# A change to a kernel

A Trainium2 kernel in Tile for eight cores. Each change is traced through the code before it is run; then its result is given, and at the end why.

## The inputs

From the reference program:

~~~python
D_MODEL = 1024
BATCH = 1
SEQ = 2048
DEPTH = 1
GDN_HEAD_DIM = 128
GDN_WIDTH = D_MODEL // 2
GDN_HEADS = GDN_WIDTH // GDN_HEAD_DIM
GDN_CONV = 4
CHUNK = 64
SC_WIDTH = D_MODEL - GDN_WIDTH
SC_GROUPS = 8
SC_CONV = 3
MIX_WIDTH = GDN_WIDTH + SC_WIDTH
IN_COLS = 4 * GDN_WIDTH + 2 * GDN_HEADS + 3 * SC_WIDTH
N_MEM = 256
XATTN_HEADS = 4
XATTN_HEAD_DIM = D_MODEL // XATTN_HEADS
D_FF = ((8 * D_MODEL + 3 * 256 - 1) // (3 * 256)) * 256
EPS = 1e-6
kernel_name = "hybrid_gdn_shortconv_memxattn_block"
_drawn_inputs = setup_float32
def setup_float32(seed: int = 0) -> dict:
    key = jax.random.key(0)
    ks = jax.random.split(key, 24)
    f32 = jnp.float32
    L = DEPTH
    def dense(k, fan_in, shape):
        return jax.random.normal(k, shape, f32) * (fan_in ** -0.5)
    def gain(k, n):
        return 1.0 + 0.02 * jax.random.normal(k, (L, n), f32)
    dt = jnp.exp(jax.random.uniform(ks[5], (L, GDN_HEADS), f32, np.log(1e-3), np.log(1e-1)))
    return {
        "x": jax.random.normal(ks[0], (BATCH, SEQ, D_MODEL), f32),
        "mem": jax.random.normal(ks[1], (BATCH, N_MEM, D_MODEL), f32),
        "norm_mix_g": gain(ks[2], D_MODEL),
        "w_in": dense(ks[3], D_MODEL, (L, D_MODEL, IN_COLS)),
        "conv_qkv_w": dense(ks[4], GDN_CONV, (L, GDN_CONV, 3 * GDN_WIDTH)),
        "a_log": jnp.log(jax.random.uniform(ks[6], (L, GDN_HEADS), f32, 1.0, 16.0)),
        "dt_bias": dt + jnp.log(-jnp.expm1(-dt)),
        "gdn_norm_g": gain(ks[7], GDN_HEAD_DIM),
        "conv_sc_w": dense(ks[8], SC_CONV, (L, SC_CONV, SC_WIDTH)),
        "sc_norm_g": gain(ks[9], SC_WIDTH),
        "w_out": dense(ks[10], MIX_WIDTH, (L, MIX_WIDTH, D_MODEL)),
        "norm_x_g": gain(ks[11], D_MODEL),
        "norm_mem_g": gain(ks[12], D_MODEL),
        "w_xq": dense(ks[13], D_MODEL, (L, D_MODEL, D_MODEL)),
        "w_xk": dense(ks[14], D_MODEL, (L, D_MODEL, D_MODEL)),
        "w_xv": dense(ks[15], D_MODEL, (L, D_MODEL, D_MODEL)),
        "w_xo": dense(ks[16], D_MODEL, (L, D_MODEL, D_MODEL)),
        "norm_ffn_g": gain(ks[17], D_MODEL),
        "w_gate": dense(ks[18], D_MODEL, (L, D_MODEL, D_FF)),
        "w_up": dense(ks[19], D_MODEL, (L, D_MODEL, D_FF)),
        "w_down": dense(ks[20], D_FF, (L, D_FF, D_MODEL)),
        "norm_final_g": 1.0 + 0.02 * jax.random.normal(ks[21], (D_MODEL,), f32),
    }
def setup_float32(seed=0):
    import zlib
    import numpy as np
    out = dict(_drawn_inputs(seed))
    spreads = {}
    factors = {'gdn_norm_g': 7.845,
     'sc_norm_g': 4.825,
     'norm_x_g': 8.0,
     'norm_mem_g': 8.0,
     'norm_ffn_g': 4.748,
     'norm_final_g': 2.747}
    for name, (base, spread) in spreads.items():
        noise = np.random.default_rng([zlib.crc32(name.encode()), seed]).standard_normal(out[name].shape)
        drawn = base * np.exp(spread * noise) if base else spread * noise
        out[name] = __import__('jax').numpy.asarray(drawn.astype(out[name].dtype))
    for name, factor in factors.items():
        out[name] = (out[name] * factor).astype(out[name].dtype)
    return out
def setup_inputs():
    return {k: jnp.asarray(v).astype(jnp.bfloat16) for k, v in setup_float32(0).items()}
~~~

## The kernel

This version passes the check below. Parts that the changes do not touch are left out, as marked.

~~~python
import numpy as np
import ml_dtypes
import concourse.bass as bass
import concourse.tile as tile
from concourse import mybir
from concourse.libnrt import PhysicalAddress, get_dma_mask_from_physical, logical_to_physical_core_id
BF = mybir.dt.bfloat16
F32 = mybir.dt.float32
HF = mybir.dt.float16
AF = mybir.ActivationFunctionType
OP = mybir.AluOpType
AX = mybir.AxisListType
GROUPS = [list(range(8))]
EPS = 1e-6
LEVELS = (2, 4, 8, 16, 32, 64)
def input_shard_spec():
    ab = ("core_a", "core_b")
    return {
        "mem": (None, "hbm", None),
        "w_xq": (None, None, ab),
        "w_xk": (None, None, ab),
        "w_xv": (None, None, ab),
        "w_xo": (None, ab, None),
    }
def _constants():
# ... lines 26 to 28 left out
    c["htab"] = np.tile(np.array([[0.0] + [1.0] * 7]), (128, 1))
# ... lines 30 to 33 left out
    def blk(bs):
        b = i // bs
        return (b[:, None] // 2 == b[None, :] // 2) & (b[:, None] % 2 == 1) & (b[None, :] % 2 == 0)
# ... lines 37 to 47 left out
def kernel(tc, ins, outs):
    nc = tc.nc
    PE, ACT, DVE, POOL, SP = nc.tensor, nc.scalar, nc.vector, nc.gpsimd, nc.sync
    out = outs[0]
    pid = nc.partition_id()
    SIG_SET, LOG_SET, SILU_SET = "sigmoid_and_others", "natural_log_exp_and_others", "silu_and_others"
    TABLED = (AF.Exp, AF.Ln, AF.Sigmoid, AF.Silu)
    phase = {"load": None, "uses": []}
    def order(later, earlier):
        tc.add_manual_dep(later.ins, earlier.ins.name,
                          mybir.DependencyInfo(mybir.DependencyClass.NoSync, mybir.DependencyReason.DATA),
                          reason="table order")
    def act_phase(name):
        load = ACT.preload_act_table_set(name)
        for u in phase["uses"]:
            order(load, u)
        if phase["load"] is not None:
            order(load, phase["load"])
        phase["load"], phase["uses"] = load, []
    def act(o, i, f, **kw):
        r = ACT.activation(out=o, in_=i, func=f, **kw)
        if f in TABLED:
            order(r, phase["load"])
            phase["uses"].append(r)
        return r
    def mm(o, l, r, start, stop):
        return PE.matmul(o, l, r, start=start, stop=stop, skip_group_check=True)
    def tt(o, a, b, op, eng=None):
        return (eng or DVE).tensor_tensor(out=o, in0=a, in1=b, op=op)
    def stt(o, a, s, b, op0, op1, **kw):
        return DVE.scalar_tensor_tensor(out=o, in0=a, scalar=s, in1=b, op0=op0, op1=op1, **kw)
    def ts(o, a, s1, op0, s2=None, op1=None, eng=None):
        kw = {} if op1 is None else {"op1": op1}
        return (eng or DVE).tensor_scalar(out=o, in0=a, scalar1=s1, scalar2=s2, op0=op0, **kw)
    from contextlib import ExitStack
    with ExitStack() as es:
        es.enter_context(tc.manual_schedule(engines={mybir.EngineType.PE}))
        P = es.enter_context(tc.sbuf_pool(name="persist", bufs=1))
        WIN = es.enter_context(tc.sbuf_pool(name="win", bufs=6))
        PS = es.enter_context(tc.psum_pool(name="ps", bufs=1))
        def pst(name="mm", bufs=4, shape=(128, 512), dt=F32):
            return PS.tile(list(shape), dt, name=name, tag=name, bufs=bufs)
        early_pool = tc.sbuf_pool(name="early", bufs=1)
        E_ = early_pool.__enter__()
        scratch = P.tile([128, 16384], HF, name="scratch", tag="AB", bufs=1)
        def carve(o, n):
            return scratch[:, o:o + n]
        x = ins["x"]
        xt = P.tile([128, 2, 1024], BF, name="xt")
        xh = E_.tile([3, 1024], BF, name="xh", tag="blk", bufs=2)[:]
# ... lines 98 to 105 left out
        ctile = P.tile([128, call.shape[1]], BF, name="ctile")
# ... lines 107 to 112 left out
        rowsa = E_.tile([56, 128], BF, name="rowsa")
        rowsb = E_.tile([41, 128], BF, name="rowsb")
        pos = {}
        def row_load(tile_, base, r0, nm, n, eng):
            src = ins[nm]
            flat = src[0, :] if len(src.shape) == 2 else src[0, :, :].flatten()
            eng.dma_start(out=tile_[r0:r0 + n, :], in_=flat.rearrange("(r p) -> r p", p=128))
            pos[nm] = base + r0
# ... lines 121 to 124 left out
        def load_win(c0, eng=SP):
            t = WIN.tile([128, 8, 512], BF, name="win")
            for k2 in range(2):
                eng.dma_start(out=t[:, 4 * k2:4 * k2 + 4, :], in_=winv[:, 4 * k2:4 * k2 + 4, c0:c0 + 512])
            return t
        wab = E_.tile([128, 8, 8], BF, name="wab")
# ... lines 131 to 133 left out
        memt = E_.tile([128, 1024], BF, name="memt")
        SP.dma_start(out=memt[:], in_=ins["mem"][0, :, :])
        wqk = WIN.tile([128, 8, 512], BF, name="win")
        wvo = WIN.tile([128, 8, 512], BF, name="win")
        for nm, dst, c0 in (("w_xk", wqk, 256), ("w_xq", wqk, 0), ("w_xv", wvo, 0)):
            SP.dma_start(out=dst[:, :, c0:c0 + 256], in_=ins[nm][0, :, :].rearrange("(k p) n -> p k n", p=128))
        wo = E_.tile([128, 2, 1024], BF, name="wo")
        SP.dma_start(out=wo[:], in_=ins["w_xo"][0, :, :].rearrange("(k p) n -> p k n", p=128))
        wz, wc, wh, wb = [load_win(c0) for c0 in (1536, 2568, 3080, 2056)]
        adt = E_.tile([128, 8], BF, name="adt")
# ... lines 144 to 152 left out
        ones = P.tile([128, 128], BF, name="ones")
        DVE.memset(ones[:], 1.0)
        idh = P.tile([128, 128], HF, name="idh")
        DVE.tensor_copy(idh[:], identb)
        ident = idh[:]
        nident = P.tile([128, 128], HF, name="nident")
        triu = E_.tile([128, 128], F32, name="triu")
        onesf = E_.tile([128, 128], F32, name="onesf")
        POOL.memset(onesf[:], 1.0)
        ts(nident[:], ident, -1.0, OP.mult, eng=POOL)
        YN = []
# ... lines 164 to 171 left out
        mhalf = P.tile([128, 1], F32, name="mhalf")
        DVE.memset(mhalf[:], -0.5)
        epst = P.tile([128, 1], F32, name="epst")
        DVE.memset(epst[:], EPS)
        eps = epst[:, 0:1]
        onet = P.tile([128, 1], F32, name="onet")
# ... lines 178 to 182 left out
        vecs = P.tile([128, 97], F32, name="vecs")
        def vec(nm, j):
            return vecs[:, pos[nm] + j:pos[nm] + j + 1]
        sm = lambda n, w, dt=F32: P.tile([128, w], dt, name=n)
        junk = P.tile([128, 1024], BF, name="junk")
        junk2 = carve(13312, 1024)
        def sum_squares(src, n, name, parts=128, eng=None):
            ss = P.tile([parts, 1], F32, name="ss_" + name)
            if eng is DVE:
                stt(junk2[0:parts, 0:n], src, 1.0, src, OP.mult, OP.mult, accum_out=ss[:])
            else:
                act(junk[0:parts, 0:n], src, AF.Square, accum_out=ss[:])
            return ss
        def rstd_of(ss, n, name, parts=128):
            v = P.tile([parts, 1], F32, name="v_" + name)
            ts(v[:], ss, 1.0 / n, OP.mult, EPS, OP.add, eng=POOL)
            r = P.tile([parts, 1], F32, name="r_" + name)
            tt(r[:], v[:], mhalf[0:parts, :], OP.pow, POOL)
            return r
        def rstd_log(ss, n, name):
            l = P.tile([128, 1], F32, name="l_" + name)
            act(l[:], ss, AF.Ln, scale=1.0 / n, bias=eps)
            r = P.tile([128, 1], F32, name="r_" + name)
            act(r[:], l[:], AF.Exp, scale=-0.5)
            return r
        kdg = carve(14336, 1024).rearrange("p (m t) -> p m t", m=8)
        xnT = E_.tile([128, 8, 260], HF, name="xnT")
# ... lines 210 to 216 left out
        ss3 = E_.tile([128, 3], F32, name="ss3")
        DVE.memset(ss3[:], 1.0)
        hmask = E_.tile([128, 1], F32, name="hmask")
# ... lines 220 to 230 left out
        l3 = E_.tile([128, 3], F32, name="l3")
        act(l3[:, 0:2], ss3[:, 0:2], AF.Ln, scale=1.0 / 1024, bias=eps)
        act(l3[:, 2:3], ss3[:, 2:3], AF.Ln, scale=1.0 / 1024, bias=nb1[:, 0:1])
        r3 = E_.tile([128, 3], F32, name="r3")
        act(r3[:], l3[:], AF.Exp, scale=-0.5)
        dg = []
        for t in range(2):
            d = P.tile([128, 128], HF, name="dg%d" % t)
            ts(d[:], ident, r3[:, 2 * t:2 * t + 1], OP.mult)
            dg.append(d)
        dgh = E_.tile([3, 3], HF, name="dgh")
        stt(dgh[:], ident[0:3, 0:3], r3[0:3, 1:2], hmask[0:3, 0:1].to_broadcast([3, 3]), OP.mult, OP.mult)
        for k in range(8):
# ... lines 244 to 248 left out
            if k % 2:
                act(xnT[:, k, 0:259], pt[:, 0:259], AF.Copy, scale=g)
            else:
                ts(xnT[:, k, 0:259], pt[:, 0:259], g, OP.mult)
        pab = pst("gd", 4)
# ... lines 254 to 258 left out
        ab = E_.tile([128, 2, 8], F32, name="ab")
# ... lines 260 to 262 left out
        nabs = E_.tile([128, 2, 8], F32, name="nabs")
        stt(nabs[:], ab[:], -1.0, ab[:], OP.mult, OP.min)
        e1 = E_.tile([128, 2, 8], F32, name="e1")
        act(e1[:], nabs[:], AF.Exp)
        l1 = E_.tile([128, 2, 8], F32, name="l1")
# ... lines 268 to 271 left out
        sp_ = E_.tile([128, 2, 4], F32, name="sp_")
        stt(sp_[:], ab[:, :, 0:4], 0.0, l1[:, :, 0:4], OP.max, OP.add)
        lnb = E_.tile([128, 2, 4], F32, name="lnb")
        stt(lnb[:], ab[:, :, 4:8], 0.0, l1[:, :, 4:8], OP.min, OP.subtract)
        gneg = E_.tile([128, 2, 4], F32, name="gneg")
# ... lines 277 to 279 left out
        qk = E_.tile([128, 4, 2, 2, 128], HF, name="qk")
        vT = E_.tile([128, 4, 2, 128], HF, name="vT")
        def project_steps(win, m, c0=0, n=259):
            ps = pst("mm", 4)
            for k in range(8):
                mm(ps[:, 0:n], win[:, k, m * 128:(m + 1) * 128], xnT[:, k, c0:c0 + n], k == 0, k == 7)
                if k % 2 and k < 7:
                    yield
            return ps
        def drain(gen):
            while True:
                try:
                    next(gen)
                except StopIteration as e:
                    return e.value
        def project(win, m, dst, c0=0, n=259):
            ps = drain(project_steps(win, m, c0, n))
            if dst is not None:
                act(dst, ps[:, 0:n], AF.Copy)
            return ps
        def conv_start(win, m, wbase, ps=None):
            src = E_.tile([128, 260], F32, name="prt", bufs=4)
            if ps is None:
                ps = project(win, m, None)
            act(src[:, 0:259], ps[:, 0:259], AF.Copy)
            acc = E_.tile([128, 256], F32, name="acc", bufs=8)
            act(acc[:], ps[:, 0:256], AF.Copy, scale=vec("conv_qkv_w", wbase + m))
            return src, acc, wbase + m
        def conv_taps(st, taps=(1, 2, 3)):
            src, acc, j = st
            for tap in taps:
                stt(acc[:], src[:, tap:tap + 256], vec("conv_qkv_w", tap * 12 + j), acc[:], OP.mult, OP.add)
        def conv_sum(ps, j):
            prods = [E_.tile([128, 260], HF, name="kprt", bufs=2) if tap > 1 else E_.tile([128, 256], F32, name="acc", bufs=8)
                     for tap in range(4)]
            acc = prods[0]
            def step(i):
                tap = (0, 2, 1, 3)[i]
                act(prods[tap][:, 0:256], ps[:, tap:tap + 256], AF.Copy, scale=vec("conv_qkv_w", tap * 12 + j))
                if i == 1:
                    tt(acc[:], acc[:], prods[2][:, 0:256], OP.add, POOL)
                if i == 3:
                    tt(prods[1][:], prods[1][:], prods[3][:, 0:256], OP.add, POOL)
                    tt(acc[:], acc[:], prods[1][:], OP.add, POOL)
            for i in range(4):
                later(i // 2, partial(step, i))
            return None, acc, j
        def conv_finish(st, dst, sqs=None, eng=POOL):
            acc = st[1]
            sg = E_.tile([128, 256], F32, name="sgm", bufs=3)
            act(sg[:], acc[:], AF.Sigmoid)
            a3 = acc[:].rearrange("p (c t) -> p c t", c=2)
            s3 = sg[:].rearrange("p (c t) -> p c t", c=2)
            tt(dst, s3, a3, OP.mult, eng)
            if sqs is not None:
                sq = E_.tile([128, 2, 128], BF, name="sq", bufs=4)
                tt(sq[:], dst, dst, OP.mult, eng)
                sqs.append(sq)
        def square_sums(sqs):
            pss = pst("gd", 4)
            for m, sq in enumerate(sqs):
                for c in range(2):
                    mm(pss[:, c * 4 + m:c * 4 + m + 1], sq[:, c, :], ones[:, 0:1], True, True)
            return pss
        def split_rows(src, n, name):
            rsp = E_.tile([128, 2, n], HF, name="rsp" + name)
            ts(rsp[:, 0, :], src, 0.25, OP.mult)
            stt(rsp[:, 1, :], src, 0.25, rsp[:, 0, :], OP.mult, OP.subtract)
            return rsp
        def rows_of(rsp, n, name):
            p = pst("gd", 4, (128, 512), HF)
            PE.transpose(p[0:2 * n, 0:128], rsp[:].rearrange("p a b -> p (a b)"), ident)
            return p
        def rows_copy(p, n, name):
            RT = E_.tile([2 * n, 128], HF, name="RT" + name)
            DVE.tensor_copy(RT[:], p[0:2 * n, 0:128])
            return RT
        sqk = []
        def k_project(m):
            kprt = E_.tile([128, 260], HF, name="kprt", bufs=2)
            project(wk, m, kprt[:, 0:259])
            return kprt
        def k_conv(m, kprt):
            pc = pst("mm", 4)
            for tap in range(4):
                mm(pc[:, 0:256], kdg[:, 4 * (m - 2) + tap, :], kprt[:, tap:tap + 256], tap == 0, tap == 3)
            sg = E_.tile([128, 256], F32, name="sgm", bufs=3)
            act(sg[:], pc[:, 0:256], AF.Sigmoid)
            dst = qk[:, m, :, 0, :]
            tt(dst, pc[:, 0:256].rearrange("p (c t) -> p c t", c=2), sg[:].rearrange("p (c t) -> p c t", c=2), OP.mult)
            sq = E_.tile([128, 2, 128], BF, name="sq", bufs=4)
            tt(sq[:], dst, dst, OP.mult)
            sqk.append(sq)
        k0 = conv_start(wk, 0, 4)
# ... lines 374 to 394 left out
        from collections import deque
        from functools import partial
        fillers = deque()
        bc4 = lambda a: a.unsqueeze(2).to_broadcast([128, 4, 128])
        b4 = lambda a: a.unsqueeze(1).to_broadcast([128, 4, 128])
        r4 = lambda a: a.rearrange("p (h j) -> p h j", h=4)
        paced, pending, clock, manual = deque(), [], [0], [True]
        def later(n, fn):
            if manual[0]:
                pending.append((clock[0] + n, fn))
            else:
                fn()
        def pace(fn, first=False):
            if manual[0]:
                (paced.appendleft if first else paced.append)(fn)
            else:
                fn()
        def run_due():
            while True:
                due = [e for e in pending if e[0] <= clock[0]]
                if not due:
                    return
                pending.remove(due[0])
                due[0][1]()
        def fill(n):
            i = 0
            while n > 0 and fillers:
                if next(fillers[0], 0) == 0:
                    fillers.popleft()
                n -= 1
                clock[0] += 1
                if i in (0, 2) and paced:
                    paced.popleft()()
                i += 1
                run_due()
        def pace_conv(st, dst, sqs=None):
            def step(tap):
                conv_taps(st, (tap,))
                if tap == 3:
                    later(2, lambda: conv_finish(st, dst, sqs))
            for tap in range(1, 4):
                pace(partial(step, tap))
        def flush():
            while paced:
                paced.popleft()()
            clock[0] += 1000
            run_due()
            manual[0] = False
        sqq = []
        def v_piece(m):
            ps = yield from project_steps(wv, m)
            if m < 2:
                st = conv_start(wv, m, 8, ps)
                pace_conv(st, vT[:, m])
            else:
                st = conv_sum(ps, 8 + m)
                later(13, lambda: conv_finish(st, vT[:, m]))
        zg = E_.tile([128, 4, 256], HF, name="zg")
        def z_piece(m):
            ps = yield from project_steps(wz, m, 3, 256)
            zc = E_.tile([128, 260], F32, name="prt", bufs=4)
            act(zc[:, 0:256], ps[:, 0:256], AF.Copy)
            th = E_.tile([128, 256], F32, name="sgm", bufs=3)
            def last():
                act(th[:], th[:], AF.Exp, scale=-1.0)
                tt(zg[:, m, :], zc[:, 0:256], th[:], OP.mult, POOL)
            later(1, lambda: ts(th[:], zc[:, 0:256], -60.0, OP.max))
            later(2, lambda: act(th[:], th[:], AF.Exp, scale=-1.0))
            later(3, lambda: act(th[:], th[:], AF.Ln, bias=onet[:, 0:1]))
            later(4, last)
        mixT = P.tile([128, 8, 256], HF, name="mixT")
        sc = {}
        def c_piece(m):
            ps = yield from project_steps(wc, m)
            sc["c"] = E_.tile([128, 260], F32, name="prt", bufs=4)
            act(sc["c"][:, 0:259], ps[:, 0:259], AF.Copy)
        def h_piece(m):
            ps = yield from project_steps(wh, m)
            ch = E_.tile([128, 260], F32, name="ch", bufs=2)
            hb = E_.tile([128, 260], F32, name="prt", bufs=4)
            act(hb[:, 0:259], ps[:, 0:259], AF.Copy)
            tt(ch[:, 0:259], hb[:, 0:259], sc["c"][:, 0:259], OP.mult, POOL)
            acc = E_.tile([128, 256], F32, name="sacc", tag="acc", bufs=8)
            sc[m] = acc
            def tap_ops(tap):
                stt(acc[:], ch[:, 1 + tap:257 + tap], vec("conv_sc_w", tap * 4 + m), acc[:], OP.mult, OP.add)
            def first():
                act(acc[:], ch[:, 1:257], AF.Copy, scale=vec("conv_sc_w", m))
                for tap in range(1, 3):
                    later(tap, partial(tap_ops, tap))
            later(6, first)
        def b_piece(m):
            ps = yield from project_steps(wb, m, 3, 256)
            y = E_.tile([128, 256], HF, name="y", bufs=4)
            ysq = E_.tile([128, 256], BF, name="ysq", bufs=4)
            if m == 3:
                def last():
                    tt(y[:], ps[:, 0:256], sc[m][:], OP.mult)
                    act(ysq[:], y[:], AF.Square)
                later(6, last)
            else:
                bc = E_.tile([128, 256], F32, name="sgm", bufs=3)
                act(bc[:], ps[:, 0:256], AF.Copy)
                def prod():
                    tt(y[:], bc[:], sc[m][:], OP.mult, POOL)
                    tt(ysq[:], y[:], y[:], OP.mult, POOL)
                later(1 if m < 2 else 5, prod)
            sc["y", m] = (y, ysq)
        def y_norm(m):
            y, ysq = sc["y", m]
            pn = pst("gd", 4)
            mm(pn[:, 0:256], C["g64"], ysq[:], True, True)
            yl = E_.tile([128, 256], F32, name="yl", tag="acc", bufs=8)
            yr = E_.tile([128, 256], HF, name="yr", bufs=2)
            def scaled():
                with tc.high_priority():
                    stt(mixT[:, 4 + m, :], y[:], vec("sc_norm_g", m), yr[:], OP.mult, OP.mult)
            later(1, lambda: act(yl[:], pn[:, 0:256], AF.Ln, scale=1.0 / 64, bias=eps))
            later(2, lambda: act(yr[:], yl[:], AF.Exp, scale=-0.5))
            later(4, scaled)
        memT = E_.tile([128, 8, 128], HF, name="memT")
        KT = E_.tile([128, 2, 128], HF, name="KT")
        VT = E_.tile([128, 2, 128], HF, name="VT")
        WqT = E_.tile([128, 2, 8, 128], BF, name="WqT")
        absend = E_.tile([128, 2048], HF, name="absend")
        g16 = sm("g16", 8)
        def mem_transpose():
            ts(g16[:], vecs[:, pos["norm_x_g"]:pos["norm_x_g"] + 8], 1.0 / 16, OP.mult)
            for k4 in range(2):
                pt = pst("mm", 4)
                for k in range(4):
                    kk = 4 * k4 + k
                    mm(pt[:, k * 128:(k + 1) * 128], memt[:, kk * 128:(kk + 1) * 128], dgm[:], True, True)
                j = pos["norm_mem_g"] + 4 * k4
                tt(memT[:, 4 * k4:4 * k4 + 4, :], r4(pt[:]), bc4(vecs[:, j:j + 4]), OP.mult)
        def mem_kv(dst, src, c0):
            ps = pst("mm", 4)
            for d in range(2):
                for k in range(8):
                    mm(ps[:, d * 128:(d + 1) * 128], src[:, k, c0 + d * 128:c0 + (d + 1) * 128], memT[:, k, :], k == 0, k == 7)
                    if k % 4 == 3 and (d, k) != (1, 7):
                        yield
            act(dst[:], ps[:, 0:256].rearrange("p (d m) -> p d m", d=2), AF.Copy)
        def mem_wq(d):
            if True:
                for k4 in range(2):
                    pt = pst("mm", 4, (128, 512), BF)
                    for k in range(4):
                        PE.transpose(pt[:, k * 128:(k + 1) * 128], wqk[:, 4 * k4 + k, d * 128:(d + 1) * 128], identb)
                    act(WqT[:, d, 4 * k4:4 * k4 + 4, :], r4(pt[:]), AF.Copy)
        def mem_a():
            for k4 in range(2):
                ps = pst("mm", 4)
                for k in range(4):
                    for d in range(2):
                        mm(ps[:, k * 128:(k + 1) * 128], WqT[:, d, 4 * k4 + k, :], KT[:, d, :], d == 0, d == 1)
                    if k == 1:
                        yield
                pace(partial(tt, absend[:, k4 * 512:(k4 + 1) * 512].rearrange("p (k m) -> p k m", k=4), r4(ps[:]),
                             bc4(g16[:, 4 * k4:4 * k4 + 4]), OP.mult), True)
                if k4 == 0:
                    yield
        def mem_b():
            for n in range(2):
                ps = pst("mm", 4)
                for d in range(2):
                    mm(ps[:], VT[:, d, :], wo[:, d, n * 512:(n + 1) * 512], d == 0, d == 1)
                    if d == 0:
                        yield
                act(absend[:, 1024 + n * 512:1024 + (n + 1) * 512], ps[:], AF.Copy)
                if n == 0:
                    yield
        def norm_steps(m):
            y_norm(m)
            return
            yield
        zs = [z_piece(m) for m in range(4)]
        vs = [v_piece(m) for m in range(1, 4)]
        fillers.extend([vs[0], vs[1], mem_kv(KT, wqk, 256), mem_kv(VT, wvo, 0), vs[2], mem_a(), mem_b()])
        cs_, hs_, bs_ = [[f(m) for m in range(4)] for f in (c_piece, h_piece, b_piece)]
        fillers.extend([cs_[0], hs_[0], cs_[1], hs_[1], bs_[0], bs_[1], zs[0], zs[1], norm_steps(0), cs_[2], hs_[2], bs_[2],
                        zs[2], norm_steps(1), zs[3], norm_steps(2), cs_[3], hs_[3], bs_[3]])
        last_tabled = vs[-1]
        act_phase(LOG_SET)
        pq0 = project(wq, 0, None)
# ... lines 580 to 587 left out
        R = E_.tile([128, 16], F32, name="R")
# ... lines 589 to 593 left out
        es4 = E_.tile([128, 4, 8], F32, name="es4")
# ... lines 595 to 603 left out
        RT = rows_copy(prow, 8, "k")
# ... lines 605 to 613 left out
        for c in range(2):
# ... lines 615 to 618 left out
            E = E_.tile([128, 4, 128], HF, name="E", bufs=2)
# ... lines 620 to 622 left out
        sc4 = E_.tile([128, 4, 8], F32, name="sc4")
# ... lines 624 to 633 left out
        dgm = E_.tile([128, 128], HF, name="dgm")
        ts(dgm[:], ident, rmem[:, 0:1], OP.mult)
        v0 = conv_start(wv, 0, 8)
        for c in range(2):
            pu = pst("gd", 4)
            for h in range(4):
                mm(pu[:, h * 128:(h + 1) * 128], T[c][:, h, :], ident, True, False)
                mm(pu[:, h * 128:(h + 1) * 128], ident, ident, False, True)
            act(U[c][:], r4(pu[:]), AF.Copy)
            mem_wq(c)
        for c in range(2):
# ... lines 645 to 652 left out
        def token_side(c, j, src, slot, dst):
            p = pst("mm" if len(j) > 1 else "gd", 4, (128, 512), HF)
            for h in range(4):
                PE.transpose(p[:, h * 128:(h + 1) * 128], src(h), ident)
            if len(j) > 1:
                if c:
                    pace(partial(tt, dst[1], r4(p[:]), bc4(j[1]), OP.mult), True)
                pace(partial(tt, dst[0], r4(p[:]), bc4(j[0]), OP.mult), True)
                if c:
                    pass
                else:
                    for h in range(4):
                        later(4 + h // 2, partial(act, dst[1][:, h, :], p[:, h * 128:(h + 1) * 128], AF.Copy,
                                                  scale=j[1][:, h:h + 1]))
                return
            for i, (s_, d) in enumerate(zip(j, dst)):
                if i == 0 or c:
                    tt(d, r4(p[:]), bc4(s_), OP.mult)
                else:
                    for h in range(4):
                        act(d[:, h, :], p[:, h * 128:(h + 1) * 128], AF.Copy, scale=s_[:, h:h + 1])
        rhs = [carve(6144 + 1024 * c, 1024).rearrange("p (h j) -> p h j", h=4) for c in range(2)]
        KD = [carve(11264 + 512 * c, 512).rearrange("p (h j) -> p h j", h=4) for c in range(2)]
        QD = [E_.tile([128, 4, 128], HF, name="qd%d" % c) for c in range(2)]
        WU = [E_.tile([128, 4, 256], HF, name="wu%d" % c) for c in range(2)]
        for bs in LEVELS:
# ... lines 679 to 681 left out
            with tc.high_priority():
# ... lines 683 to 695 left out
                for c in range(2):
# ... lines 697 to 700 left out
                    if bs > 2:
                        tr = act(T[c][:].rearrange("p h (n s b) -> p h n s b", s=2, b=half)[:, :, :, 0, :],
                            pt[:, c * 256:(c + 1) * 256].rearrange("p (h n b) -> p h n b", h=4, b=half), AF.Copy)
                        if bs == 64:
                            phase["uses"].append(tr)
            fill(4 if bs < 16 else 3)
            with tc.high_priority():
                for c in range(2):
# ... lines 709 to 713 left out
                    tt(us, pu[:, 0:256].rearrange("p (h n b) -> p h n b", h=4, b=bs), us, OP.add)
            fill(4 if bs < 16 else 3)
            if bs == 64:
                while last_tabled in fillers:
                    fill(1)
                assert not paced and vs[-1] not in fillers
                act_phase(LOG_SET)
                hp = tc.high_priority()
                hp.__enter__()
                pssq = square_sums(sqq)
                lssq = sm("lssq", 8)
                act(lssq[:], pssq[:, 0:8], AF.Ln, bias=eps)
                hp.__exit__(None, None, None)
            if bs == 16:
                for c in range(2):
                    token_side(c, (sc4[:, 0, 4 * c:4 * c + 4], sc4[:, 1, 4 * c:4 * c + 4]),
                               lambda h: qk[:, h, c, 0, :], None, (rhs[c][:, :, 0:128], KD[c][:]))
        hp = tc.high_priority()
        hp.__enter__()
        for c in range(2):
            token_side(c, (sc4[:, 2, 4 * c:4 * c + 4],), lambda h: vT[:, h, c, :], None, (rhs[c][:, :, 128:256],))
        hp.__exit__(None, None, None)
        fill(4)
        hp = tc.high_priority()
        hp.__enter__()
        for c in range(2):
            for hh in range(2):
# ... lines 741 to 745 left out
                if hh:
                    act(WU[c][:, 2 * hh:2 * hh + 2, :], src, AF.Copy)
                else:
                    DVE.tensor_copy(WU[c][:, 2 * hh:2 * hh + 2, :], src)
            if c == 0:
                fill(2)
        hp.__exit__(None, None, None)
        hp = tc.high_priority()
        hp.__enter__()
        M1 = E_.tile([128, 4, 128], HF, name="M1")
        B1 = E_.tile([128, 4, 128], HF, name="B1")
        M2T = E_.tile([128, 4, 128], HF, name="M2T")
        for hh in range(2):
# ... lines 759 to 762 left out
            for h2 in range(2):
                h = 2 * hh + h2
                stt(M1[:, h, :], ident, sc4[:, 3, h:h + 1], pm[:, h2 * 256:h2 * 256 + 128], OP.mult, OP.subtract)
            act(B1[:, 2 * hh:2 * hh + 2, :], pm[:].rearrange("p (h e) -> p h e", h=2)[:, :, 128:256], AF.Copy)
        pm2 = pst("gd", 4)
        for h in range(4):
# ... lines 769 to 773 left out
        ts(lrq[:], lssq[:], -0.5, OP.mult, float(-0.5 * np.log(128.0)), OP.add)
        rho = sm("rho", 8)
        tt(rho[:], lrq[:], lamc, OP.add)
        erho = sm("erho", 8)
        act(erho[:], rho[:], AF.Exp)
        rspq = split_rows(rho[:], 8, "q")
        fill(5)
        hp = tc.high_priority()
        hp.__enter__()
        send = carve(12288, 1024).rearrange("p (h j) -> p h j", h=4)
        pmt, pbt = pst("gd", 4), pst("gd", 4)
        for h in range(4):
            sl = slice(h * 128, (h + 1) * 128)
            mm(pmt[:, sl], M1[:, h, :], M2T[:, h, :], True, True)
            mm(pbt[:, sl], M2T[:, h, :], B1[:, h, :], True, False)
            mm(pbt[:, sl], KD[1][:, h, :], WU[1][:, h, 128:256], False, True)
        act(send[:, :, 0:128], r4(pmt[:]), AF.Copy)
        DVE.tensor_copy(send[:, :, 128:256], r4(pbt[:]))
        hp.__exit__(None, None, None)
        flush()
        region.close()
        recv = E_.tile([128, 8, 1024], HF, name="recv")
        with tc.collective(replica_groups=GROUPS, shared_outs=[recv[:]], sems=1) as cc:
            (rs_,) = cc.sems
            cc.remote_dma_broadcast_einops(recv[:], send[:].rearrange("p h e -> p (h e)"), remote_sem=rs_,
                                           repeat="R p f -> S p R f")
            cc.wait_inc(rs_, 16, acquire=[recv[:]])
        fill(6)
        AB = P.tile([128, 2, 8, 1024], HF, name="AB", tag="AB")
        for half in range(2):
            with tc.collective(replica_groups=GROUPS, shared_outs=[AB[:, half]], sems=1) as cc:
                (rs2,) = cc.sems
                cc.remote_dma_broadcast_einops(AB[:, half], absend[:, half * 1024:(half + 1) * 1024], remote_sem=rs2,
                                               repeat="R p f -> S p R f")
# ... lines 808 to 811 left out
        with tc.high_priority():
# ... lines 813 to 815 left out
            for c in (1, 0):
                pkq[c] = pst("gd", 4)
                for h in range(4):
                    mm(pkq[c][:, h * 128:(h + 1) * 128], qk[:, h, c, 0, :], qk[:, h, c, 1, :], True, True)
        fill(2)
        AT_ = {}
        for c in (1, 0):
            with tc.high_priority():
# ... lines 824 to 827 left out
                ET = E_.tile([128, 4, 128], HF, name="E", bufs=2)
                at = E_.tile([128, 4, 128], HF, name="at%d" % c)
# ... lines 830 to 832 left out
            AT_[c] = at
            fill(4)
        PT = E_.tile([128, 4, 2, 128], HF, name="PT")
        P2 = E_.tile([128, 4, 128], HF, name="P2")
        for c in (1, 0):
            with tc.high_priority():
                pp = pst("gd", 4)
                for h in range(4):
                    sl = slice(h * 128, (h + 1) * 128)
                    mm(pp[:, sl], WU[c][:, h, 0:128], AT_[c][:, h, :], True, False)
                    mm(pp[:, sl], QD[c][:, h, :], nident[:], False, True)
                act(P2[:] if c else PT[:, :, 0, :], r4(pp[:]), AF.Copy, scale=-1.0)
        fill(4)
        with tc.high_priority():
            pp = pst("gd", 4)
            for h in range(4):
                mm(pp[:, h * 128:(h + 1) * 128], M1[:, h, :], P2[:, h, :], True, True)
            act(PT[:, :, 1, :], r4(pp[:]), AF.Copy)
        Sh = E_.tile([128, 8, 4, 128], HF, name="Sh")
        rv = recv[:].rearrange("p r (h e) -> p r h e", h=4)
        POOL.memset(Sh[:, 0], 0.0)
        POOL.tensor_copy(Sh[:, 1], rv[:, 0, :, 128:256])
        for r in range(1, 7):
            for hh in range(2):
                ps = pst("gd", 4)
                hs = slice(2 * hh, 2 * hh + 2)
                for h2 in range(2):
                    h = 2 * hh + h2
                    mm(ps[:, h2 * 128:(h2 + 1) * 128], rv[:, r, h, 0:128],
                       rv[:, 0, h, 128:256] if r == 1 else Sh[:, r, h, :], True, True)
                with tc.high_priority():
                    tt(Sh[:, r + 1, hs], ps[:, 0:256].rearrange("p (h e) -> p h e", h=2), rv[:, r, hs, 128:256], OP.add)
                fill(2)
        while cs_[3] in fillers and fillers[0] is not cs_[3]:
            fill(1)
        wov = ins["w_out"][0, :, :].rearrange("(k p) n -> p k n", p=128)
        wout = []
        for n in range(2):
            t = WIN.tile([128, 8, 512], BF, name="win")
# ... lines 872 to 874 left out
        def wout_part(t, n, ks):
            if (t, n) not in pwo:
                pwo[t, n] = pst("mm", 4)
            for k in ks:
                mm(pwo[t, n][:], mixT[:, k, t * 128:(t + 1) * 128], wout[n][:, k, :], k == 4, k == 7)
        Sin = E_.tile([128, 4, 128], HF, name="Sin")
        with tc.high_priority():
            DVE.tensor_copy(Sin[:].rearrange("p h e -> p (h e)").unsqueeze(1),
                            Sh[:].rearrange("p r h e -> p r (h e)")[:, bass.ds(pid, 1), :])
        def wout_all(ks, ts_=(0, 1)):
            for t in ts_:
                for n in range(2):
                    wout_part(t, n, ks)
        fill(2)
        osqs, ozs = [], []
        for hh in range(2):
# ... lines 891 to 897 left out
                mm(po[:, h2 * 256:(h2 + 1) * 256], Sin[:, h, :], PT[:, h].rearrange("p c t -> p (c t)"), False, h2 == 1)
            osq = E_.tile([128, 512], BF, name="osq", bufs=2)
            act(osq[:], po[:], AF.Square)
            oz = E_.tile([128, 512], HF, name="oz", bufs=2)
            tt(oz[:], po[:], zg[:, 2 * hh:2 * hh + 2, :].rearrange("p h t -> p (h t)"), OP.mult)
            osqs.append(osq); ozs.append(oz)
        wout_all((4,))
        fill(4)
        for hh in range(2):
            pn = pst("gd", 4)
            mm(pn[:], ones[:], osqs[hh][:], True, True)
            ol = E_.tile([128, 512], F32, name="ol", tag="blk", bufs=2)
            r = act(ol[:], pn[:], AF.Ln, scale=1.0 / 128, bias=eps)
            if hh:
                order(r, norm_exp)
            orr = E_.tile([128, 512], HF, name="orr", bufs=2)
            norm_exp = act(orr[:], ol[:], AF.Exp, scale=-0.5)
            stt(mixT[:, 2 * hh:2 * hh + 2, :].rearrange("p h t -> p (h t)"), ozs[hh][:], vec("gdn_norm_g", 0), orr[:],
                OP.mult, OP.mult)
            if hh == 0:
                wout_all((5,), (0,))
        fill(99)
        wout_all((5,), (1,))
        wout_all((6,))
        y_norm(3)
        wout_all((0, 1))
        early_pool.__exit__(None, None, None)
        L = es.enter_context(tc.sbuf_pool(name="late", bufs=1, reuse_waits="tile"))
        FW = es.enter_context(tc.sbuf_pool(name="ffw", bufs=14, reuse_waits="tile"))
        wg = ins["w_gate"][0, :, :].rearrange("(k p) n -> p k n", p=128)
# ... lines 928 to 930 left out
        for f in range(11):
            pair = []
            for src in (wg, wu_):
                t = FW.tile([128, 8, 256], BF, name="fw")
# ... lines 935 to 938 left out
        for f in range(11):
            t = FW.tile([128, 2, 1024], BF, name="fw")
            SP.dma_start(out=t[:], in_=wd[:, 2 * f:2 * f + 2, :])
            wds.append(t)
        gfin = L.tile([128, 1024], BF, name="gfin")
        SP.dma_start(out=gfin[:], in_=ins["norm_final_g"][:].unsqueeze(0).to_broadcast([128, 1024]))
        h1 = L.tile([128, 2, 1024], HF, name="h1")
        h2 = L.tile([128, 2, 1024], HF, name="h2")
        hT = L.tile([128, 8, 256], HF, name="hT")
        pr = L.tile([128, 2, 4, 256], HF, name="pr")
        prT = L.tile([128, 8, 256], HF, name="prT")
        fT = L.tile([128, 8, 256], HF, name="fT")
        rx = [None, None]
        drec = [None, None]
        cp = [0]
        def evac(dst, src):
            cp[0] += 1
            if cp[0] % 2:
                DVE.tensor_copy(dst, src)
            else:
                act(dst, src, AF.Copy)
        def h1_part(t, n):
            nsl = slice(n * 512, (n + 1) * 512)
            wout_part(t, n, (2, 3, 7))
            tt(h1[:, t, nsl], pwo[t, n][:], xt[:, t, nsl], OP.add)
        def h1_stats(t):
            rx[t] = rstd_log(sum_squares(h1[:, t, :], 1024, "h1%d" % t)[:], 1024, "h1%d" % t)
        def h1_transpose(t):
            for k4 in range(2):
                pt = pst("gd", 4, (128, 512), HF)
                for k in range(4):
                    kk = 4 * k4 + k
                    PE.transpose(pt[:, k * 128:(k + 1) * 128], h1[:, t, kk * 128:(kk + 1) * 128], ident)
                evac(hT[:, 4 * k4:4 * k4 + 4, t * 128:(t + 1) * 128], r4(pt[:]))
        smx = []
        for t in range(2):
            smx.append([L.tile([128, 4], F32, name="%s%d" % (n, t)) for n in ("rmax", "nb_", "sums", "rec")])
            drec[t] = L.tile([128, 4, 128], HF, name="drec%d" % t)
# ... lines 977 to 992 left out
        def probs_transpose(t, n):
            if True:
                pt = pst("gd", 4)
                for j in range(4):
                    r = 4 * n + j
                    mm(pt[:, j * 128:(j + 1) * 128], pr[:, t, r // 2, (r % 2) * 128:(r % 2) * 128 + 128],
                       drec[t][:, r // 2, :], True, True)
                evac(prT[:, 4 * n:4 * n + 4, t * 128:(t + 1) * 128], r4(pt[:]))
        ssh2 = [sm("ssh2%d" % t, 2) for t in range(2)]
        def attend(t, n):
            nsl = slice(n * 512, (n + 1) * 512)
            ps = pst("mm", 4)
            for r in range(8):
                mm(ps[:], prT[:, r, t * 128:(t + 1) * 128], AB[:, 1, r, n * 512:(n + 1) * 512], r == 0, r == 7)
            tt(h2[:, t, nsl], ps[:], h1[:, t, nsl], OP.add)
            act(junk[:, nsl], h2[:, t, nsl], AF.Square, accum_out=ssh2[t][:, n:n + 1])
        rh2 = [None, None]
        def h2_rstd(t):
            nb2, l2, r2 = sm("nb2%d" % t, 1), sm("l2%d" % t, 1), sm("r2%d" % t, 1)
            if t:
                ts(nb2[:], ssh2[t][:, 0:1], 1.0 / 1024, OP.mult, EPS, OP.add, eng=POOL)
                ts(l2[:], ssh2[t][:, 1:2], 1.0 / 1024, OP.mult, nb2[:, 0:1], OP.add, eng=POOL)
                tt(r2[:], l2[:], mhalf[:], OP.pow, POOL)
                rh2[t] = r2
            else:
                ts(nb2[:], ssh2[t][:, 0:1], 1.0 / 1024, OP.mult, EPS, OP.add)
                act(l2[:], ssh2[t][:, 1:2], AF.Ln, scale=1.0 / 1024, bias=nb2[:, 0:1])
                act(r2[:], l2[:], AF.Exp, scale=-0.5)
                rh2[t] = r2
        def h2_norm(t):
            rf = rh2[t]
            dgf = L.tile([128, 128], HF, name="dgf", bufs=2)
            ts(dgf[:], ident, rf[:, 0:1], OP.mult)
            for k4 in range(2):
                pt = pst("gd", 4)
                for k in range(4):
                    kk = 4 * k4 + k
                    mm(pt[:, k * 128:(k + 1) * 128], h2[:, t, kk * 128:(kk + 1) * 128], dgf[:], True, True)
                j = pos["norm_ffn_g"] + 4 * k4
                tt(fT[:, 4 * k4:4 * k4 + 4, t * 128:(t + 1) * 128], r4(pt[:]), bc4(vecs[:, j:j + 4]), OP.mult)
# ... lines 1033 to 1056 left out
        hff = L.tile([128, 22, 256], BF, name="hff")
        def gate_up(f, c0, n):
            ps = pst("mm", 4)
            for gu in range(2):
                wt = fws[f // 2][gu]
                for k in range(8):
                    mm(ps[:, gu * n:(gu + 1) * n], wt[:, k, (f % 2) * 128:(f % 2) * 128 + 128], fT[:, k, c0:c0 + n], k == 0, k == 7)
            sg = L.tile([128, 256], BF, name="sg", bufs=3)
            act(sg[:, 0:n], ps[:, 0:n], AF.Silu)
            tt(hff[:, f, c0:c0 + n], ps[:, n:2 * n], sg[:, 0:n], OP.mult)
# ... lines 1067 to 1075 left out
        every = P.tile([128, 2, 8, 1024], BF, name="every", tag="AB", bufs=1)
# ... lines 1077 to 1080 left out
        fg = L.tile([128, 2, 1024], HF, name="fg")
        ob = L.tile([128, 2, 1024], BF, name="ob")
        yd = L.tile([128, 8, 128], HF, name="yd")
        class Chunk:
            def __init__(self, t, pr, npieces):
                self.t, self.pr, self.name = t, pr, "%d_%d" % (t, pr.start)
                self.ssp = sm("ssp" + self.name, 3)
                self.i, self.bias = 0, None
                w = 1024 // npieces
                self.pieces = [slice(i * w, (i + 1) * w) for i in range(npieces)]
            def columns(self, pd, c0, n):
                t, pr, nsl = self.t, self.pr, slice(c0, c0 + n)
                fin = L.tile([128, 512], HF, name="fin", bufs=4)
                tt(fin[pr, 0:n], pd[pr, 0:n], h2[pr, t, nsl], OP.add)
                sq = self.ssp[pr, self.i:self.i + 1]
                act(junk[pr, nsl], fin[pr, 0:n], AF.Square, accum_out=sq)
                if c0 + n < 1024:
                    nb = sm("bias%s%d" % (self.name, self.i), 1)
                    ts(nb[pr], sq, 1.0 / 1024, OP.mult, epst[pr, 0:1] if self.bias is None else self.bias, OP.add)
                    self.bias = nb[pr, 0:1]
                tt(fg[pr, t, nsl], fin[pr, 0:n], gfin[pr, nsl], OP.mult)
                self.i += 1
# ... lines 1103 to 1144 left out
                def to_rows(ch, d0, d1):
                    pt = pst("gd", 4)
                    for j in range(d1 - d0):
                        mm(pt[0:ch.pr.stop, j * 128:(j + 1) * 128], yd[:, d0 + j, 0:ch.pr.stop], ident, True, True)
                    ch.columns(pt, d0 * 128, (d1 - d0) * 128)
                    if d1 == 8:
                        ch.send()
# ... lines 1152 to 1163 left out
~~~

## The check

Each version is built for the chip and then run in the instruction-level simulator with its race detector on. The run must end, and the outputs must be finite and agree with the reference within bounds. A version can fail by a data race, a semaphore race, a deadlock, NaN or inf, wrong values, a read of memory that it has not written, or a refusal by the build. The simulator fills memory that was never written with NaN and refuses most reads of bytes that still belong to an earlier tile. Tile gives a tile its slot at its first write; tiles of one tag take their slots in the order in which the code first writes them, while other ready work may be reordered; a deadlock over slots is found when the kernel is built.

## Change 1, to the kernel above

~~~diff
--- before.py
+++ after.py
@@ -322,7 +322,7 @@
                     tt(prods[1][:], prods[1][:], prods[3][:, 0:256], OP.add, POOL)
                     tt(acc[:], acc[:], prods[1][:], OP.add, POOL)
             for i in range(4):
-                later(i // 2, partial(step, i))
+                later(1 + i, partial(step, i))
             return None, acc, j
         def conv_finish(st, dst, sqs=None, eng=POOL):
             acc = st[1]
@@ -570,7 +570,7 @@
             yield
         zs = [z_piece(m) for m in range(4)]
         vs = [v_piece(m) for m in range(1, 4)]
-        fillers.extend([vs[0], vs[1], mem_kv(KT, wqk, 256), mem_kv(VT, wvo, 0), vs[2], mem_a(), mem_b()])
+        fillers.extend([vs[0], vs[1], mem_kv(KT, wqk, 256), vs[2], mem_kv(VT, wvo, 0), mem_a(), mem_b()])
         cs_, hs_, bs_ = [[f(m) for m in range(4)] for f in (c_piece, h_piece, b_piece)]
         fillers.extend([cs_[0], hs_[0], cs_[1], hs_[1], bs_[0], bs_[1], zs[0], zs[1], norm_steps(0), cs_[2], hs_[2], bs_[2],
                         zs[2], norm_steps(1), zs[3], norm_steps(2), cs_[3], hs_[3], bs_[3]])
@@ -662,7 +662,7 @@
                     pass
                 else:
                     for h in range(4):
-                        later(4 + h // 2, partial(act, dst[1][:, h, :], p[:, h * 128:(h + 1) * 128], AF.Copy,
+                        later(2 + h // 2, partial(act, dst[1][:, h, :], p[:, h * 128:(h + 1) * 128], AF.Copy,
                                                   scale=j[1][:, h:h + 1]))
                 return
             for i, (s_, d) in enumerate(zip(j, dst)):
@@ -725,7 +725,7 @@
                 act(lssq[:], pssq[:, 0:8], AF.Ln, bias=eps)
                 hp.__exit__(None, None, None)
             if bs == 16:
-                for c in range(2):
+                for c in (1, 0):
                     token_side(c, (sc4[:, 0, 4 * c:4 * c + 4], sc4[:, 1, 4 * c:4 * c + 4]),
                                lambda h: qk[:, h, c, 0, :], None, (rhs[c][:, :, 0:128], KD[c][:]))
         hp = tc.high_priority()
@@ -777,7 +777,7 @@
         erho = sm("erho", 8)
         act(erho[:], rho[:], AF.Exp)
         rspq = split_rows(rho[:], 8, "q")
-        fill(5)
+        fill(3)
         hp = tc.high_priority()
         hp.__enter__()
         send = carve(12288, 1024).rearrange("p (h j) -> p h j", h=4)
@@ -798,7 +798,7 @@
             cc.remote_dma_broadcast_einops(recv[:], send[:].rearrange("p h e -> p (h e)"), remote_sem=rs_,
                                            repeat="R p f -> S p R f")
             cc.wait_inc(rs_, 16, acquire=[recv[:]])
-        fill(6)
+        fill(8)
         AB = P.tile([128, 2, 8, 1024], HF, name="AB", tag="AB")
         for half in range(2):
             with tc.collective(replica_groups=GROUPS, shared_outs=[AB[:, half]], sems=1) as cc:
@@ -862,7 +862,7 @@
                        rv[:, 0, h, 128:256] if r == 1 else Sh[:, r, h, :], True, True)
                 with tc.high_priority():
                     tt(Sh[:, r + 1, hs], ps[:, 0:256].rearrange("p (h e) -> p h e", h=2), rv[:, r, hs, 128:256], OP.add)
-                fill(2)
+                fill(2 if r == 1 else 1)
         while cs_[3] in fillers and fillers[0] is not cs_[3]:
             fill(1)
         wov = ins["w_out"][0, :, :].rearrange("(k p) n -> p k n", p=128)
@@ -901,8 +901,7 @@
             oz = E_.tile([128, 512], HF, name="oz", bufs=2)
             tt(oz[:], po[:], zg[:, 2 * hh:2 * hh + 2, :].rearrange("p h t -> p (h t)"), OP.mult)
             osqs.append(osq); ozs.append(oz)
-        wout_all((4,))
-        fill(4)
+        fill(8)
         for hh in range(2):
             pn = pst("gd", 4)
             mm(pn[:], ones[:], osqs[hh][:], True, True)
@@ -915,10 +914,9 @@
             stt(mixT[:, 2 * hh:2 * hh + 2, :].rearrange("p h t -> p (h t)"), ozs[hh][:], vec("gdn_norm_g", 0), orr[:],
                 OP.mult, OP.mult)
             if hh == 0:
-                wout_all((5,), (0,))
-        fill(99)
-        wout_all((5,), (1,))
-        wout_all((6,))
+                fill(99)
+        wout_all((4,))
+        wout_all((5, 6))
         y_norm(3)
         wout_all((0, 1))
         early_pool.__exit__(None, None, None)
~~~

### Trace

**Step 1. The hunks in order.**
- a) `conv_sum`: the four tap steps go from due offsets 0,0,1,1 to 1,2,3,4. Touches PSUM tag `mm` and SBUF tags `kprt` (2) and `acc` (8).
- b) First filler list: `vs[2]` goes before `mem_kv(VT, ...)`. Touches `mm`, `wv`, `wvo`, VT.
- c) `token_side`: the c=0 copies into KD[0] go from offset 4,4,5,5 to 2,2,3,3.
- d) `bs == 16`: chunk order (1, 0). Touches `paced`, tag `mm`, rhs, KD.
- e) `fill(5)` becomes `fill(3)` before `flush()`.
- f) `fill(6)` becomes `fill(8)` after the recv collective.
- g) r loop: two fills for r=1, one fill for r=2..6, per hh.
- h) `wout_all((4,))` is removed after the po loop, and `fill(4)` becomes `fill(8)`.
- i) `fill(99)` moves under `hh == 0`; (4,), then (5, 6) follow the loop. Touches all four `mm` banks and `mixT`.

**Step 2. The tick clock.** `project_steps` yields at k=1,3,5 and then ends, so it takes 4 ticks. `mem_kv`, `mem_a` and `mem_b` also yield three times, 4 ticks each. `norm_steps` takes 1.
The seven first items fill ticks 1-28. c0, h0, c1, h1, b0, b1 end at 52; z0, z1 at 60; norm 0 at 61; c2, h2, b2 at 73; z2 at 77; norm 1 at 78; z3 at 82; norm 2 at 83; c3 at 87; h3 at 91; b3 at 95.
Printed fills give 8 ticks for each of bs=2,4,8 and 6 for each of 16,32,64: 42 at the end of bs=64. Fills in left-out lines could only add.

**Step 3. Hunk a: does a step read something not yet produced?** v2 ends on tick 8. The body runs before `clock[0] += 1`, so offset 1 is due at clock 8 and steps run on ticks 8,9,10,11. Tap order is 0,2,1,3.
At i=1 `tt(acc[:], acc[:], prods[2]...)` has both inputs written. At i=3 prods[1] (i=2) and prods[3] exist. v2's finish has due clock 7+13=20, after 11.
v3 now ends at tick 16: steps 16-19, finish at 28. Each read follows its write.

**Step 4. Hunk a: slots.** `kprt` first writes fall at 9 and 11 for v2, at 17 and 19 for v3. The tick-17 tile needs v2's prods[2] released; its last reader is the POOL add at tick 9. v3's prods[3] needs v2's prods[3], last read at 11.
The `mm` bank of v2 is read until tick 11 while KT's bank (9) opens; v3's until 19 while VT's (17) opens. Those readers are ACT copies that depend on no later PE instruction, so PE's fixed order cannot close a cycle through them.

**Step 5. Hunk b: tables and consumers.** Could v3's Sigmoid be issued after `act_phase(LOG_SET)` at bs=64? It comes at tick 28, earlier than before and before 42. `while last_tabled in fillers` sees v3 gone.
`mem_b` reads VT, whose copy is traced at tick 20, before `mem_b` starts at 25. `mem_a` keeps 21-24 and KT is ready at 12. `wv` is freed sooner, which only helps later `win` tiles.

**Step 6. Hunks c and d: the paced queue.** After tick 30, c=1 puts KD1 then rhs1 at the left, and c=0 puts rhs0: [rhs0, rhs1, KD1]. `if i in (0, 2) and paced` pops at ticks 31, 33, 34. The queue is empty well before `assert not paced`, if no longer backlog stands behind it: v1's three taps were queued at tick 4 and two pops per fill clear them.
`partial` binds `dst`, `j` and `p` at the call, and `src(h)` is called at once, so the loop variable c is not captured late.
KD[0] copies fall at ticks 32 and 33, after its transposes. Their destination is scratch columns 11264-11775; KD[1] has 11776-12287, rhs 6144-8191, send from 12288. Carvings of T and U are in left-out lines and are not judged.
The two `p` tiles hold two `mm` banks. Following first writes include h0 (33), c1 (37), h1 (41). tok1's last read is at 34.

**Step 7. Hunk e: can `flush()` break a chain?** `flush` adds 1000 and runs what is due, but a nested `later` inside it stays pending until the next tick. If h's `first` were pending, its taps would come late.
Ticks now are 42+4+2+3=51 against 53. h1 ended with clock 43, so `first` ran at 49 and taps at 50 and 51. b0's product ran at 48. Nothing printed is pending at 51.
b1 then ends at tick 52 with `manual` False, so its product runs at once, after the last tap of `sc[1]`. Later h pieces run `first` and taps in line.

**Step 8. Hunk f.** 51+8=59 equals the former 53+6. absend was finished near tick 28, before its broadcast. No filler printed touches scratch after AB takes its tag.

**Step 9. Hunk g.** 59+2+8+4=73. Then r=1 gives 4 and r=2..6 give 10: 87, where c3 ends. The `while cs_[3]` loop does nothing. The next `fill(2)` reaches 89, inside h3. zg is complete at 82, before the po loop reads it.
The wout tiles in `win` come after nine earlier ones; two of the six slots belong to wv and wvo, whose last reads are before tick 24.

**Step 10. Hunks h and i: the `mm` banks.** The four `pwo` tiles hold all four `mm` banks until `h1_part`, so any `project_steps` after `wout_all((4,))` would wait for ever. Does one remain? 89+8 exceeds 95, so h3 and b3 are finished in `fill(8)`, and `fill(99)` is a second guard. `wout_all((4,))` now follows both.
b3's bank is read by `last`, run at once, and needs no later PE work. `y_norm(3)` and pn use `gd`.

**Step 11. Accumulation and mixT.** Each `pwo` bank sees k=4 first (start), then 5,6, 0,1, and 2,3,7 (stop). By the Trainium skill's PSUM page, a first matmul with the clearing flag followed by unflagged ones in the bank accumulates correctly; no other group shares these banks.
mixT 4,5,6 are written by norms at ticks 61, 78, 83; 0 and 1 by the hh=0 `stt`; 7 by `y_norm(3)`. All precede their readers in trace order, and early-pool tiles are used only before its exit.

**Step 12. Forecast.** No fault was found on printed lines. The riskiest change is the tail of `mm` use, closed by `fill(8)` and `fill(99)` standing before `wout_all((4,))`; next is the earlier flush, closed by h1's taps ending at tick 51. Hidden fills leave some doubt. The version is expected to pass.

Verdict before the run: it passes the check (chance of passing: 87 in 100).

### Result

The version passed the check.

## Why change 1 passed

A near version deadlocked:

~~~text
concourse.bass_interp.DeadlockException: Deadlock detected!
Tile every_2505 (needed by I-2506, InstMemset from kernel.py::1079) is waiting for a slot of tag 'AB' of pool 'persist' (bufs=1); all of that tag's slots are held by AB_1279.
Tile mm_1581 (needed by I-1582, InstMatmult from kernel.py::74) is waiting for a slot of tag 'mm' (without tag= or offset=, a tile's tag is its name) of pool 'ps' (bufs=4); all of that tag's slots are held by mm_1544, mm_1575, mm_1577, mm_1579.
If the tiles on a line above must be live at the same time, raise bufs= for their tag or give some of them another tag.
[cut]
~~~

From that version to this one:

~~~diff
--- before.py
+++ after.py
@@ -902,6 +902,5 @@
             tt(oz[:], po[:], zg[:, 2 * hh:2 * hh + 2, :].rearrange("p h t -> p (h t)"), OP.mult)
             osqs.append(osq); ozs.append(oz)
-        wout_all((4,))
-        fill(4)
+        fill(8)
         for hh in range(2):
             pn = pst("gd", 4)
@@ -916,8 +915,7 @@
                 OP.mult, OP.mult)
             if hh == 0:
-                wout_all((5,), (0,))
-        fill(99)
-        wout_all((5,), (1,))
-        wout_all((6,))
+                fill(99)
+        wout_all((4,))
+        wout_all((5, 6))
         y_norm(3)
         wout_all((0, 1))
~~~

The tag `mm` has four banks, and PE is under `tc.manual_schedule`, so its matmuls run in written order. The four `pwo` tiles opened by `wout_all((4,))` fill the tag and are read only in `h1_part`. Every projection must therefore be finished before that call. The rule comes from the code: `bufs=4` and the fixed PE order.

The shortened fills end at tick 89 after `fill(2)`, by the printed fills. There c3 has ended (87), but h3 has done two of its four ticks. The near version called `wout_all((4,))` at that point. Its message fits: `mm_1544` is likely h3's half-filled bank, and `mm_1575`, `mm_1577`, `mm_1579` are likely the first three `pwo` tiles. `mm_1581`, likely the fourth, waits for a slot. h3's last matmuls stood in the `fill(4)` behind it on PE, so the bank could never be released. The wait of `every` on tag `AB` is likely a consequence, since AB's readers come later.

Here `fill(8)` comes first and runs the six remaining ticks, ending h3 and b3 at 95; `fill(99)` is a second guard before `wout_all((4,))`. In the earlier passing kernel the longer fills protected the same call: 73 + 24 = 97 already exceeds 95.

On a chip. No chip run of this version is shown, and a pass in the simulator leaves that open.

The trace in hindsight. The forecast was right. Step 10 decided it: it saw that the four `pwo` tiles take every `mm` bank and asked whether a projection remained. It spoke of a projection that starts after `wout_all((4,))`; the near message points to the closer case, likely a bank opened before the call and only half filled, which step 9's "89, inside h3" already locates. The tick counts in steps 2, 7 and 9 rest on printed fills, and step 9's nine `win` tiles include three whose loads are left out. The pass settles, for the build and the simulator, the doubts about hidden fills, the unseen carvings of T and U in step 6, and the earlier `flush()`.

To carry over. When fills are cut in a kernel whose PE order is fixed, recount where the projection pieces end, and check that none is unfinished where long-lived accumulators take the last banks of their tag.
